# A change to a kernel

A Trainium2 kernel in raw Bass. Each change is traced through the code before it is run; then its result is given, and at the end why.

## The inputs

From the reference program:

~~~python
D_MODEL = 1024
BATCH = 1
SEQ = 512
DEPTH = 4
N_MIXERS = 3
N_A = (DEPTH + 2) // 3
N_B = (DEPTH + 1) // 3
N_C = DEPTH // 3
D_RNN = 1280
A_HEADS = 16
A_HEAD_DIM = D_RNN // A_HEADS
A_CONV = 4
LRU_C = 8.0
D_SGU = D_MODEL
SGU_CHUNK = 128
SGU_GROUPS = 8
SGU_GROUP_DIM = D_SGU // SGU_GROUPS
D_CONV = D_MODEL
C_CONV = 3
D_FF = 4 * D_MODEL
EPS = 1e-6
DEPTH_2 = 1
HEAD_DIM = 64
RWKV_HEADS = 16
RWKV_DIM = RWKV_HEADS * HEAD_DIM
DECAY_LORA = 64
AAA_LORA = 64
GATE_LORA = 160
GN_EPS = HEAD_DIM * 1e-5
RWKV_IN = 3 * RWKV_DIM + DECAY_LORA + AAA_LORA + GATE_LORA
DIL_GROUPS = ((128, 1), (512, 4), (2048, 16))
HEADS_PER_GROUP = 4
ATTN_HEADS = 3 * HEADS_PER_GROUP
ATTN_DIM = ATTN_HEADS * HEAD_DIM
ATTN_OUT_DIM = HEADS_PER_GROUP * HEAD_DIM
IN_SPLITS = (RWKV_DIM, RWKV_DIM, RWKV_DIM, DECAY_LORA, AAA_LORA, GATE_LORA,
             ATTN_DIM, ATTN_DIM, ATTN_DIM, D_MODEL, D_MODEL)
N_IN = RWKV_IN + 3 * ATTN_DIM + 2 * D_MODEL
MEM_LEN = 256
XATTN_HEADS = 4
def setup_inputs(seed=0):
    out = dict(first_inputs(seed))
    for name, value in second_inputs(seed + 1).items():
        if name != "x":
            out[name + "_2"] = value
    return out
def setup_inputs(seed=0):
    import zlib
    import numpy as np
    out = dict(_drawn_inputs(seed))
    spreads = {}
    factors = {'a_gate_a_b': 3.317,
     'norm_mix_g_2': 4.253,
     'a0_2': 4.094,
     'gn_w_2': 8.0,
     'gn_b_2': 8.0,
     'norm_x_g_2': 8.0,
     'norm_mem_g_2': 8.0,
     'norm_ffn_g_2': 11.236,
     'norm_final_g_2': 7.452}
    for name, (base, spread) in spreads.items():
        noise = np.random.default_rng([zlib.crc32(name.encode()), seed]).standard_normal(out[name].shape)
        drawn = base * np.exp(spread * noise) if base else spread * noise
        out[name] = __import__('jax').numpy.asarray(drawn.astype(out[name].dtype))
    for name, factor in factors.items():
        out[name] = (out[name] * factor).astype(out[name].dtype)
    return out
~~~

## The kernel

This version passes the check below. Parts that the changes do not touch are left out, as marked.

~~~python
import math
from contextlib import ExitStack
import concourse.bass as bass
from concourse import mybir
ALU = mybir.AluOpType
ACT = mybir.ActivationFunctionType
AX = mybir.AxisListType
F32 = mybir.dt.float32
F32R = mybir.dt.float32r
P = 128
T = 512
D = 1024
ND = D // P
FF = 4 * D
DRNN = 1280
NR = DRNN // P
HDA = 80
EPS = 1e-6
LOG_DECAY = math.exp(-0.5)
GN_EPS = 64 * 1e-5
CH = 64
NC = T // CH
NH2 = 8
# ... lines 24 to 29 stand in the diff
        self.name, self.w, self.groups, self.upg, self.kb, self.col, self.row0 = name, w, groups, upg, kb, col, row0
        self.rhs, self.kind, self.period, self.swap, self.n, self.only1, self.hook = rhs, kind, period, swap, n, only1, hook
class At:
    def __init__(self, st, i, c, half):
        self.j, self.st, self.c, self.i, self.half_i = i + c, st, c, i, half
    def unit(self, s):
        return self.i * self.st.upg + (self.st.u0 + self.c * self.st.upg + s)
    def slot(self, s):
# ... lines 38 to 40 left out
    def group(self):
        return self.i + (self.st.g0 + self.c)
# ... lines 43 to 59 left out
def build(nc, a, out):
# ... lines 61 to 64 left out
    def pers(name, shape, dt=F32):
        n = 4
        for s in shape[1:]:
# ... lines 68 to 70 left out
        return nc.alloc_sbuf_tensor_at(name, shape, dt, offset=off)
# ... lines 72 to 77 left out
    XH_AT = used[0]
# ... lines 79 to 83 left out
    rs = pers("rs", [P, T])
    acc = pers("acc", [P, T])
    tmp = pers("tmp", [P, 2, T + 8])
# ... lines 87 to 91 left out
    c8 = pers("c8", [P, 2, 2 * NR])
    ARENA = used[0]
    LIMIT = nc.sbuf_top
    def at(name, kib, shape, dt=F32, base_at=None):
        n = 4
        for s in shape[1:]:
            n *= s
        off = (ARENA if base_at is None else base_at) + int(kib * KIB)
        assert base_at is not None or off + n <= LIMIT, (name, off + n, LIMIT)
        return nc.alloc_sbuf_tensor_at(name, shape, dt, offset=off)
    hh = at("hh", 0, [P, 16, T], F32R)
    hl = at("hl", 32, [P, 16, T], F32R)
    yh = at("yh", 40, [P, NR, T], F32R)
    yl = at("yl", 60, [P, NR, T], F32R)
    xtok = at("xtok", 0, [P, 4, D])
    rows = at("rows", 16, [P, 4, P])
    ga = at("ga", 0, [P, NR, T])
# ... lines 109 to 116 stand in the diff
    wsT = at("wsT", 32, [P, 8, P])
    wsr = at("wsr", 36, [P, 8, P])
    vtok = at("vtok", 80, [P, 2, 4, P])
    sbrow = at("sbrow", 84, [1, 8 * P])
    gcs = at("gcs", 0, [P, 2, T])
    pc = at("pc", 4, [P, 2, T + 8])
    cv = at("cv", 9, [P, 2, T])
    qT = at("qT", 0, [P, 6, T])
    kT = at("kT", 12, [P, 6, T])
# ... lines 126 to 147 left out
    XT_AT = XH_AT - 16 * KIB
    rt = at("rt", 0, [P, 8, T], base_at=XT_AT)
    ck = {n_: at("c" + n_, 2 * i_, [P, NH2, CH], base_at=XH_AT) for i_, n_ in enumerate(["X", "Z", "Yt", "W0", "U", "ST"])}
    Vt, Bt, Kt, TM = ([at(f"c{n_}{i_}", 2 * k_ + (12, 8)[i_], [P, NH2, CH], base_at=(XH_AT, XT_AT)[i_]) for i_ in range(2)]
                      for k_, n_ in enumerate(["Vt", "Bt", "Kt", "TM"]))
    TLB, TLK = ([at(f"{n_}{i_}", 4 * k_ + (20, 0)[i_], [P, NH2, 2, CH], base_at=(XH_AT, XT_AT)[i_]) for i_ in range(2)]
                for k_, n_ in enumerate(["TLB", "TLK"]))
    mk = at("mk", 28, [P, 8, CH], base_at=XH_AT)
    i64 = at("i64", 30.25, [P, CH], base_at=XH_AT)
    srci = at("srci", 30.5, [P, CH], mybir.dt.int32, base_at=XH_AT)
    tgti = at("tgti", 30.75, [P, CH], mybir.dt.int32, base_at=XH_AT)
    inta = at("inta", 31, [P, CH], mybir.dt.int32, base_at=XH_AT)
    intb = at("intb", 31.25, [P, CH], mybir.dt.int32, base_at=XH_AT)
    srcf = at("srcf", 31.5, [P, CH], base_at=XH_AT)
    tgtf = at("tgtf", 31.75, [P, CH], base_at=XH_AT)
    gl = at("gl", 0, [P, 16, T], base_at=XH_AT)
# ... lines 164 to 179 left out
    ps = [ctx.enter_context(nc.psum_tensor(f"ps{i}", [P, T], F32)) for i in range(8)]
# ... lines 181 to 187 left out
    evac = sem("tiles_evacuated")
# ... lines 189 to 194 left out
    chain = sem("vector_chain")
    S = {}
    def s(name):
        if name not in S:
            S[name] = sem(name)
        return S[name]
# ... lines 201 to 203 left out
    def stage(name, *args, **kw):
        st = Stage(name, *args, **kw)
        st.u0, st.g0, st.a0, st.q0, st.t0, st.n0 = (count[k] for k in "ugaqtn")
        st.norm = (count["q"], count["n"] - 1)
        back = {"x": ND, "h": 16, "y": 5 * st.upg if st.upg == 2 else ND + 2 * (name == "merge"), "m": None}[st.rhs]
        st.need0 = count["t"] - back if (st.hook or st.rhs in "hy") and back else None
        st.s0 = 8 * count["n"]
        st.nosplit = name in ("l3_mlp_down1", "ffn_down1")
        st.loop = st.kind in ("relu", "resid", "fin", "gelu", "sigm", "scale", "gelusq")
        tiles = 2 * st.groups
        if st.nosplit:
            st.kind = "last"
        count["u"] += st.groups * st.upg
        count["g"] += st.groups
        count["a"] += {"relu": tiles, "fin": tiles, "gelu": tiles, "gelusq": tiles, "sigm": tiles, "spill": tiles, "y": tiles}.get(st.kind, 0) + kw.get("extra_a", 0)
        count["q"] += {"relu": tiles, "fin": tiles + 1, "last": tiles + 1, "gelusq": tiles + 1}.get(st.kind, 0)
        count["t"] += {"relu": tiles, "fin": tiles}.get(st.kind, 0)
        count["n"] += {"fin": 1, "last": 1, "gelusq": 1}.get(st.kind, 0)
        if st.nosplit:
            st.kind = "fin"
        stages[name] = st
        order.append(st)
        return st
# ... lines 227 to 230 left out
    lin = lambda c0: (lambda j: j * 256 + c0)
# ... lines 232 to 240 left out
    def mlp(name, w1, w2, g):
        for h in range(2):
            stage(f"{name}_up{h}", w1, 8, 1, 8, lin(h * 2048), kind="relu", hook=h == 0)
            stage(f"{name}_down{h}", w2, 4, 2, 8, lin(0), row0=h * 16, rhs="h", kind="fin" if h else "resid")
            stages[f"{name}_down{h}"].gain = g
    for l in range(4):
        kind, j = l % 3, l // 3
# ... lines 248 to 254 stand in the diff
            stage(f"l{l}_v", a["b_w_in"][0], 4, 1, 8, lin(D), kind="gelusq", hook=True)
            stage(f"l{l}_u", a["b_w_in"][0], 4, 1, 8, lin(0), kind="gelu")
            tiles_split(f"l{l}_mix", ND)
            stage(f"l{l}_out", a["b_w_out"][0], 4, 1, 8, lin(0), rhs="y", kind="fin")
        else:
            stage(f"l{l}_in", a["c_w_in"][0], 12, 1, 8, lambda j: [1, 2, 0][j % 3] * D + j // 3 * 256, kind="conv3", hook=True)
            tiles_split(f"l{l}_mix", ND)
            stage(f"l{l}_out", a["c_w_out"][0], 4, 1, 8, lin(0), rhs="y", kind="fin")
# ... lines 263 to 269 left out
    stage("q", w2nd, 3, 1, 8, lin(Q0), kind="scale", hook=True)
    stage("k", w2nd, 3, 1, 8, lin(Q0 + 768), kind="scale")
    stage("v", w2nd, 3, 1, 8, lin(Q0 + 1536), kind="tok", swap=True)
    stage("gates", w2nd, 8, 1, 8, lin(Q0 + 2304), kind="spill")
    stage("lora", w2nd, 2, 1, 8, lambda j: [3 * D, 3 * D + 32][j], kind="lora")
    stage("rkv", w2nd, 12, 1, 8, lambda j: j % 3 * D + j // 3 * 256, kind="rkv")
    tiles_split("ysplit", ND + 2)
    stage("merge", None, 8, 1, None, lin(0), rhs="y", kind="merge")
    tiles_split("msplit", ND)
    stage("out2", a["w_out_2"][0], 4, 1, 8, lin(0), rhs="y", kind="fin").gain = G_X
    stage("wq", a["xa_wq_2"][0], 4, 1, 8, lin(0), kind="scale", hook=True)
    stage("memk", a["xa_wkv_2"][0], 4, 1, 8, lin(0), rhs="m", kind="memk", n=MEM)
    stage("memv", a["xa_wkv_2"][0], 4, 1, 8, lin(D), rhs="m", kind="memv", swap=True)
    tiles_split("xsplit", ND)
    stage("xo", a["xa_wo_2"][0], 4, 1, 8, lin(0), rhs="y", kind="fin").gain = G_FFN
# ... lines 285 to 288 left out
    def weights(st, j, su):
        if st.kind == "merge":
            return (a["p_rwkv_2"][0], 0, 8, j // 2 * 256) if j % 2 == 0 else (a["p_attn_2"][0], 0, 2, j // 2 * 256)
        return st.w, st.row0 + su * st.kb, st.kb, st.col(j)
# ... lines 293 to 314 left out
    def pe_stage(pe, st):
        ops = srcs[st.rhs]
        need = (lambda k: st.need0 + k + 1) if st.need0 is not None else None
        def body(p, first):
            banks = [ps[2 * p.pair()], ps[2 * p.pair() + 1]]
            pe.wait_ge(evac, p.group() * 2 + 2)
            for su in range(st.upg):
# ... lines 322 to 326 left out
                if st.swap:
                    nt = 4 if st.rhs == "x" else 2
                    for tt in range(nt):
                        bank = banks[tt // (nt // 2)]
                        o = bank[:, tt % (nt // 2) * 256:tt % (nt // 2) * 256 + 256]
                        for k in range(kb):
                            if need and tt == 0 and p.c == 0:
                                pe.wait_ge(split, need(k))
                            for n_, (wt, oi) in enumerate(terms):
# ... lines 336 to 340 left out
                for k in range(kb):
# ... lines 342 to 346 left out
                    for mt in mts:
                        for n_, (wt, oi) in enumerate(terms):
# ... lines 349 to 362 left out
    def act_norm(act, n):
        act.wait_ge(ssum, n[1] + 1)
        nc.scalar.activation(sd[:, 0], ps[4][:], ACT.Sqrt, scale=1.0 / D, bias=small[:, 0:1]).then_inc(rooted, 1)
# ... lines 366 to 369 left out
    def link(ins):
        links[0] += 1
        ins.then_inc(chain, 1)
        nc.vector.wait_ge(chain, links[0])
    def col(k, c):
        return prm[k][:, c:c + 1]
    def gaincol(st, t):
        return prm[0][:, bass.ds(t + st.gain, 1)]
    def act_stage(act, st, dest=None, fn=None, custom=None):
        def body(p, first):
            split_next(act_split, act, p, st)
            if first:
                act_norm(act, st.norm)
            if custom:
                custom(p)
            for mt in range(2):
                t = p.j * 2 + mt
                if custom or st.kind in ("scale", "resid", "conv4", "tok", "memk", "memv"):
                    continue
                act.wait_ge(evac, p.group() * 2 + 5 + mt)
                if st.kind in ("fin", "gelusq"):
                    act.wait_ge(pooled, p.i * 2 + (st.q0 + 2 * p.c + mt))
                act.wait_ge(evac, 1)
                if st.kind == "relu":
                    nc.scalar.activation(hh[:, bass.ds(t, 1)], tmp[:, mt:mt + 1, 0:T], ACT.Square).then_inc(acted, 1)
                elif st.kind == "fin":
                    if not st.nosplit:
                        nc.scalar.activation(xh[:, bass.ds(t, 1)], x[:, bass.ds(t, 1)], ACT.Copy,
                                             scale=gaincol(st, t)).then_inc(acted, 1)
                    nc.scalar.activation(sq[:, mt:mt + 1], x[:, bass.ds(t, 1)], ACT.Square).then_inc(squared, 1)
                elif st.kind == "gelusq":
                    nc.scalar.activation(dest[:, bass.ds(t, 1)], tmp[:, mt:mt + 1, 0:T], fn).then_inc(acted, 1)
                    act.wait_ge(acted, p.i * 2 + (st.a0 + 2 * p.c + mt + 3))
                    nc.scalar.activation(sq[:, mt:mt + 1], dest[:, bass.ds(t, 1)], ACT.Square).then_inc(squared, 1)
                elif st.kind in ("gelu", "sigm"):
                    nc.scalar.activation(dest[:, bass.ds(t, 1)], tmp[:, mt:mt + 1, 0:T], fn).then_inc(acted, 1)
        run_groups(act, st, body)
    def pool_stage(pool, st):
        if st.kind not in ("relu", "fin", "gelusq"):
            return
        if st.kind in ("fin", "gelusq"):
            pool_norm_start(pool, st.n0)
        def body(p, first):
            for mt in range(2):
                if st.kind == "relu":
                    pool.wait_ge(evac, p.group() * 2 + 5 + mt)
                    nc.gpsimd.tensor_tensor(hf[:, mt], tmp[:, mt, 0:T], tmp[:, mt, 0:T], ALU.mult).then_inc(pooled, 1)
                else:
                    pool.wait_ge(squared, p.i * 2 + (st.s0 + 2 * p.c + mt + 1))
                    pool.wait_ge(pooled, p.i * 2 + (st.q0 + 2 * p.c + mt + 1))
                    nc.gpsimd.tensor_tensor(acc[:], acc[:], sq[:, mt], ALU.add).then_inc(pooled, 1)
# ... lines 421 to 425 left out
    def dve_stage(dve, st, dest=None, custom=None):
        def body(p, first):
            split_next(dve_split, dve, p, st)
            if first:
                dve_norm(dve, st.norm)
            dve.wait_ge(units, p.unit(st.upg - 1) + 3)
            b = 2 * p.pair()
            t0 = p.j * 2
            if custom:
                custom(p, b)
            elif st.kind == "relu":
                for mt in range(2):
                    nc.vector.scalar_tensor_tensor(out=tmp[:, mt, 0:T], in0=ps[b + mt][:], scalar=0.0, in1=rs[:],
                                                   op0=ALU.max, op1=ALU.mult).then_inc(evac, 1)
                for mt in range(2):
                    dve.wait_ge(acted, p.i * 2 + (st.a0 + 2 * p.c + mt + 3))
                    dve.wait_ge(pooled, p.i * 2 + (st.q0 + 2 * p.c + mt + 1))
                    t = t0 + mt
                    nc.vector.tensor_tensor(hl[:, bass.ds(t, 1)], hf[:, mt:mt + 1], hh[:, bass.ds(t, 1)],
                                            ALU.subtract).then_inc(split, 1)
            elif st.kind in ("resid", "fin"):
                for mt in range(2):
                    xt = x[:, bass.ds(t0 + mt, 1)]
                    nc.vector.tensor_tensor(xt, xt, ps[b + mt][:].rearrange("p (a n) -> p a n", a=1),
                                            ALU.add).then_inc(evac, 1)
                if st.kind == "fin" and not st.nosplit:
                    for mt in range(2):
                        t = t0 + mt
                        dve.wait_ge(acted, p.i * 2 + (st.a0 + 2 * p.c + mt + 3))
                        nc.vector.scalar_tensor_tensor(out=xl[:, bass.ds(t, 1)], in0=x[:, bass.ds(t, 1)],
                                                       scalar=gaincol(st, t), in1=xh[:, bass.ds(t, 1)],
                                                       op0=ALU.mult, op1=ALU.subtract).then_inc(split, 1)
            elif st.kind in ("gelu", "sigm", "gelusq", "spill"):
                for mt in range(2):
                    dve.wait_ge(acted, p.i * 2 + (st.a0 + 2 * p.c + mt + 1))
                    nc.vector.tensor_tensor(tmp[:, mt, 0:T], ps[b + mt][:], rs[:], ALU.mult).then_inc(evac, 1)
            elif st.kind == "scale":
                for mt in range(2):
                    nc.vector.tensor_tensor(dest[:, bass.ds(t0 + mt, 1)],
                                            ps[b + mt][:].rearrange("p (a n) -> p a n", a=1),
                                            rs[:].rearrange("p (a n) -> p a n", a=1), ALU.mult).then_inc(evac, 1)
        run_groups(dve, st, body)
# ... lines 468 to 477 left out
    GAB, GXB, LAM, CCONV, W0C, A0C, KKC, KAC = 0, 20, 40, 60, 84, 92, 100, 108
# ... lines 479 to 493 left out
    N_ROW_DMAS = sum(len(r) for r in prm_rows)
    def pool_init(pool):
        pool.sem_inc(lower, 2)
        pool.sem_inc(units, 2)
        pool.sem_inc(evac, 4)
# ... lines 499 to 514 left out
    def pool_squares(pool, norm):
        q0, n = norm[0], norm[1]
        pool_norm_start(pool, n)
        for t in range(ND):
            pool.wait_ge(squared, 8 * n + t + 1)
            pool.wait_ge(pooled, q0 + t + 1)
            nc.gpsimd.tensor_tensor(acc[:], acc[:], sq[:, t % 2], ALU.add).then_inc(pooled, 1)
# ... lines 522 to 535 left out
    def act_resplit(act, norm, g, first):
        q0, n, a0, _ = norm
        for t in range(ND):
            act.wait_ge(s("x_set"), first + t + 1)
            nc.scalar.activation(xh[:, t], x[:, t], ACT.Copy, scale=col(0, g + t)).then_inc(acted, 1)
# ... lines 541 to 543 left out
    def dve_lower(dve, norm, g, t):
        dve.wait_ge(acted, norm[2] + t + 3)
        nc.vector.scalar_tensor_tensor(out=xl[:, t], in0=x[:, t], scalar=col(0, g + t), in1=xh[:, t],
# ... lines 547 to 558 left out
    def act_init(act):
# ... lines 560 to 562 left out
        nc.scalar.activation(small[:, 24:44], small[:, 4:24], ACT.Exp, scale=-1.0).then_inc(s("lambda_exp"), 1)
    def dve_softplus(dve):
        lam = prm[2][:, LAM:LAM + 20]
        lab, e, z, z2, q = (small[:, 4:24], small[:, 24:44], small[:, 44:64], c8[:, 0], c8[:, 1])
# ... lines 567 to 570 left out
        link(nc.vector.tensor_scalar(z, e, 2.0, None, ALU.add))
# ... lines 572 to 574 left out
        link(nc.vector.tensor_scalar(q, z2, 1.0 / 21, 1.0 / 19, ALU.mult, ALU.add))
        for k in range(17, 0, -2):
            link(nc.vector.tensor_tensor(q, q, z2, ALU.mult))
            link(nc.vector.tensor_scalar(q, q, 1.0 / k, None, ALU.add))
        link(nc.vector.tensor_tensor(q, q, z, ALU.mult))
        link(nc.vector.tensor_scalar(z, lam, -1.0, 0.0, ALU.mult, ALU.max))
        link(nc.vector.scalar_tensor_tensor(out=q, in0=q, scalar=2.0, in1=z, op0=ALU.mult, op1=ALU.add))
        link(nc.vector.tensor_scalar(z2, q, -8.0, None, ALU.mult))
        link(nc.vector.tensor_scalar(q, q, 8.0, None, ALU.mult))
        nc.vector.tensor_copy(small[:, 4:5], q[:, 0:1]).then_inc(s("c8_ready"), 1)
    alinks = [0]
    def alink(ins):
        alinks[0] += 1
        ins.then_inc(s("scalar_chain"), 1)
        nc.scalar.wait_ge(s("scalar_chain"), alinks[0])
    plinks = [0]
    def plink(ins):
        plinks[0] += 1
        ins.then_inc(s("pool_chain"), 1)
        nc.gpsimd.wait_ge(s("pool_chain"), plinks[0])
    def act_upper(act, name, t, f, src=None, to=None):
        act.wait_ge(s(name + "_y"), src if src is not None else t + 1)
        nc.scalar.activation((yh if to is None else to)[:, t], f, ACT.Copy).then_inc(acted, 1)
# ... lines 598 to 630 stand in the diff
            if p.c == 0:
                for mt in range(2):
                    link(nc.vector.memset(xpad[:, mt, 0:3], 0.0))
            for mt in range(2):
                t = 2 * p.j + mt
                w = lambda k: col(1, CONVW + (j * 4 + k) * NR + t)
                nc.vector.tensor_tensor(xpad[:, mt, 3:3 + T], ps[b + mt][:], rs[:], ALU.mult).then_inc(evac, 1)
                nc.vector.wait_ge(evac, p.group() * 2 + 5 + mt)
                link(nc.vector.tensor_scalar(xc[:, t], xpad[:, mt, 3:3 + T], w(3), col(1, CONVB + j * NR + t), ALU.mult, ALU.add))
                for k in (2, 1):
                    link(nc.vector.scalar_tensor_tensor(out=xc[:, t], in0=xpad[:, mt, k:k + T], scalar=w(k), in1=xc[:, t],
                                                        op0=ALU.mult, op1=ALU.add))
                nc.vector.scalar_tensor_tensor(out=xc[:, t], in0=xpad[:, mt, 0:T], scalar=w(0), in1=xc[:, t],
                                               op0=ALU.mult, op1=ALU.add).then_inc(s(n + "_xc"), 1)
                nc.vector.wait_ge(s(n + "_xc"), t + 1)
        return custom
    def pe_a(pe, l):
# ... lines 648 to 683 stand in the diff
            dve.wait_ge(s(n + "_exp"), t + 1)
# ... lines 685 to 700 stand in the diff
    def pool_b(pool):
        pool.wait_ge(s("ws_landed"), 16)
        nc.gpsimd.affine_select(out=wsr[:], in_=wsr[:], compare_op=ALU.is_ge, fill=0.0, base=0,
                                pattern=[[0, 8], [-1, P]], channel_multiplier=1).then_inc(s("ws_masked"), 1)
    def pe_b(pe, norm):
        pe.wait_ge(s("ws_masked"), 1)
        for g in range(8):
# ... lines 708 to 727 left out
    def act_b(act, norm):
        act_norm(act, norm)
        for g in range(8):
# ... lines 731 to 735 left out
            if g:
                act_upper(act, "l1", g - 1, uu[:, g - 1])
        act_upper(act, "l1", 7, uu[:, 7])
    def dve_b(dve, norm):
# ... lines 740 to 745 left out
        for g in range(8):
            nc.vector.scalar_tensor_tensor(out=vv[:, g], in0=vv[:, g], scalar=col(0, G_B + g), in1=rs[:],
                                           op0=ALU.mult, op1=ALU.mult).then_inc(s("v_normed"), 1)
        for g in range(9):
# ... lines 750 to 752 left out
            if g:
                dve.wait_ge(s("l1_y"), g)
                dve_lower_y(dve, "l1_mix", g - 1, uu[:, g - 1])
    def dve_conv3(p, b):
        which, t0 = p.j % 3, p.j // 3 * 2
# ... lines 758 to 760 left out
        for mt in range(2):
            t = t0 + mt
            w = lambda k: col(2, CCONV + k * 8 + t)
            if which == 0:
                nc.vector.tensor_tensor(gcs[:, mt], ps[b + mt][:], rs[:], ALU.mult).then_inc(evac, 1)
            elif which == 1:
                nc.vector.tensor_tensor(tmp[:, mt, 0:T], ps[b + mt][:], rs[:], ALU.mult).then_inc(evac, 1)
                nc.vector.wait_ge(evac, p.group() * 2 + 5 + mt)
                link(nc.vector.tensor_tensor(pc[:, mt, 2:2 + T], tmp[:, mt, 0:T], gcs[:, mt], ALU.mult))
                link(nc.vector.tensor_scalar(cv[:, mt], pc[:, mt, 2:2 + T], w(2), None, ALU.mult))
                for k in (1, 0):
                    link(nc.vector.scalar_tensor_tensor(out=cv[:, mt], in0=pc[:, mt, k:k + T], scalar=w(k), in1=cv[:, mt],
                                                        op0=ALU.mult, op1=ALU.add))
            else:
                nc.vector.tensor_tensor(tmp[:, mt, 0:T], ps[b + mt][:], rs[:], ALU.mult).then_inc(evac, 1)
                nc.vector.wait_ge(evac, p.group() * 2 + 5 + mt)
                nc.vector.tensor_tensor(cv[:, mt], cv[:, mt], tmp[:, mt, 0:T], ALU.mult).then_inc(s("l2_y"), 1)
                nc.vector.wait_ge(s("l2_y"), t + 1)
                dve_lower_y(nc.vector, "l2_mix", t, cv[:, mt])
    def act_conv3(p):
        if p.j % 3 == 2:
            for mt in range(2):
                t = p.j // 3 * 2 + mt
                act_upper(nc.scalar, "l2", t, cv[:, mt])
# ... lines 785 to 789 left out
    def dve_dist(dve):
        dve.wait_ge(s("dist_iota"), 1)
        link(nc.vector.tensor_scalar(d0[:], distf[:], 0.0, NEG, ALU.is_lt, ALU.mult))
        link(nc.vector.tensor_tensor(d0[:], d0[:], distf[:], ALU.add))
        link(nc.vector.tensor_scalar(distf[:], distf[:], 128.0, NEG, ALU.is_gt, ALU.mult))
        link(nc.vector.tensor_tensor(dist[:, 0], d0[:], distf[:], ALU.add))
        for g, m in ((1, 3), (2, 15)):
# ... lines 797 to 799 left out
            link(nc.vector.tensor_tensor(dist[:, g], d0[:], distf[:], ALU.add))
    MIDPREV = (stages["mid"][0], stages["mid"][1] - 1)
    def dve_mid(dve):
        dve_norm(dve, MIDPREV)
        for t in range(ND):
            nc.vector.scalar_tensor_tensor(out=x[:, t], in0=x[:, t], scalar=col(0, G_FIN + t), in1=rs[:],
# ... lines 806 to 809 left out
    def dve_tok(p, b):
        for tt in range(4):
            ins = nc.vector.tensor_scalar(vt[:, tt, p.j * 256:p.j * 256 + 256], ps[b + tt // 2][:, tt % 2 * 256:tt % 2 * 256 + 256],
                                          rscol[:, tt:tt + 1], None, ALU.mult)
            if tt % 2:
                ins.then_inc(evac, 1)
    def pe_rscol(pe):
        pe.wait_ge(evac, stages["q"].g0 * 2 + 6)
# ... lines 818 to 832 left out
    def pe_attn(pe):
        pe.wait_ge(evac, (stages["v"].g0 + 3) * 2 + 4)
        def scores(n):
            h, i = combos[n]
            lo = 64 * (h % 2)
# ... lines 838 to 865 left out
    def dve_attn(dve):
        def score(n):
# ... lines 868 to 872 left out
            for g, k0, at_ in segs:
                w = (i + 1 - k0) * P
                x0 = k0 * P + P * (3 - i)
                ins = nc.vector.scalar_tensor_tensor(out=sc[:, n % 2, at_:at_ + w], in0=dist[:, g, x0:x0 + w],
# ... lines 877 to 884 left out
        for n, (h, i) in enumerate(combos):
            if n + 1 < 16:
                score(n + 1)
            _, width = segments(i)
# ... lines 889 to 895 left out
    def act_attn(act):
        def exp(n):
            _, width = segments(combos[n][1])
            act.wait_ge(s("at_max"), n + 1)
            nc.scalar.activation(sc[:, n % 2, 0:width], sc[:, n % 2, 0:width], ACT.Exp, scale=0.125,
                                 bias=stat[:, 2 + n % 2:3 + n % 2], accum_out=den[:, n % 2:n % 2 + 1]).then_inc(s("at_exp"), 1)
# ... lines 902 to 913 left out
    def act_gates(p):
        act = nc.scalar
        for mt in range(2):
            t = 2 * p.j + mt
            act.wait_ge(evac, p.group() * 2 + 5 + mt)
            if t >= 2:
                act.wait_ge(s(f"gate_stored{mt}"), 16 * (t // 2))
            act.activation(gsp[:, mt], tmp[:, mt, 0:T], ACT.Sigmoid).then_inc(acted, 1)
            act.wait_ge(acted, stages["gates"].a0 + t + 3)
            act.dma_start(gate_spill[t], gsp[:, mt]).then_inc(s(f"gate_stored{mt}"), 16)
    def shift(p, b, mt, mu, dest, done=None):
        nc.vector.tensor_tensor(tmp[:, mt, 1:T + 1], ps[b + mt][:], rs[:], ALU.mult).then_inc(evac, 1)
        nc.vector.wait_ge(evac, p.group() * 2 + 5 + mt)
        link(nc.vector.tensor_tensor(hf[:, mt], tmp[:, mt, 0:T], tmp[:, mt, 1:T + 1], ALU.subtract))
        ins = nc.vector.scalar_tensor_tensor(out=dest, in0=hf[:, mt], scalar=col(3, mu), in1=tmp[:, mt, 1:T + 1],
# ... lines 929 to 933 left out
    def dve_lora(p, b):
# ... lines 935 to 943 left out
        else:
            nc.vector.memset(small[:, 44:45], 0.0).then_inc(evac, 1)
            shift(p, b, 1, MU + 26, gd[:, 1], "lora_shifted")
    def act_lora(p):
        act = nc.scalar
        if p.j == 0:
            act.wait_ge(s("lora_shifted"), 1)
            act.activation(wda[0:64], wda[0:64], ACT.Tanh).then_inc(s("lora_ready"), 1)
            act.wait_ge(s("lora_shifted"), 2)
            act.activation(gd[:, 0], gd[:, 0], ACT.Sigmoid).then_inc(s("lora_ready"), 1)
        else:
            act.wait_ge(s("lora_shifted"), 3)
            act.activation(gd[:, 1], gd[:, 1], ACT.Sigmoid).then_inc(s("lora_ready"), 1)
# ... lines 957 to 973 left out
    def act_pair(act, q):
        k = rt[:, 2 + q % 2]
        act.wait_ge(s("pair_lora"), q + 1)
        act.activation(T1, ps[4][:], ACT.Sigmoid, bias=col(2, W0C + q)).then_inc(s("pair_gates"), 1)
        act.activation(T4, ps[5][:], ACT.Sigmoid, bias=col(2, A0C + q)).then_inc(s("pair_gates"), 1)
        act.wait_ge(s("pair_start"), q + 1)
        act.activation(T6, k, ACT.Square, scale=col(2, KKC + q)).then_inc(s("pair_kk"), 1)
        act.wait_ge(s("pair_cum"), q + 1)
        act.activation(T5, T2, ACT.Exp, scale=-LOG_DECAY).then_inc(s("pair_exp"), 1)
        act.activation(T3, T3, ACT.Exp, scale=-LOG_DECAY).then_inc(s("pair_exp"), 1)
        act.wait_ge(s("pair_exp"), 3 * q + 2)
        act.activation(T2, T2, ACT.Exp, scale=LOG_DECAY).then_inc(s("pair_exp"), 1)
# ... lines 986 to 1003 left out
        link(nc.vector.scalar_tensor_tensor(out=T6, in0=k, scalar=col(2, KKC + q), in1=T1, op0=ALU.mult, op1=ALU.mult))
# ... lines 1005 to 1009 left out
        link(nc.vector.scalar_tensor_tensor(out=T4, in0=T4, scalar=1.0, in1=k, op0=ALU.add, op1=ALU.mult))
# ... lines 1011 to 1018 left out
        which, jj = p.j % 3, p.j // 3
# ... lines 1020 to 1022 left out
        for mt in range(2):
# ... lines 1024 to 1176 left out
    def dve_chunks(dve):
# ... lines 1178 to 1181 left out
        def masked(dst, banks):
            for g in range(2):
                ins = nc.vector.tensor_tensor(half(dst, g), ps[banks[g]][:].rearrange("p (q a n) -> p q a n", q=4, a=2), pair, ALU.mult)
            return ins
        def prepare(c):
# ... lines 1187 to 1193 left out
            for g in range(2):
                if c:
                    dve.wait_ge(s("ck_u"), 2 * c)
                nc.vector.tensor_tensor(half(Z, g), half(TM[0], g), bc(i64[:], 4), ALU.add).then_inc(s(f"ck_z{g}"), 1)
# ... lines 1198 to 1201 left out
        for c in range(NC):
            for g in range(2):
                dve.wait_ge(s(f"ck_inv{g}"), 6 * c + 1)
                nc.vector.tensor_tensor(half(X, g), half(b3(ZB[g]), g), bc(i64[:], 4), ALU.add).then_inc(s(f"ck_x{g}"), 1)
            for l in range(1, 6):
                if l < 5:
                    nc.vector.tensor_tensor(TM[(l + 1) % 2][:], TLB[c % 2][:, :, 0], bc(mk[:, 3 + l], NH2), ALU.mult)
                for g in range(2):
                    dve.wait_ge(s(f"ck_inv{g}"), 6 * c + l + 1)
                    if l < 5:
                        nc.vector.tensor_tensor(half(X, g), half(X, g), half(b3(XB[g]), g), ALU.add).then_inc(s(f"ck_x{g}"), 1)
                    nc.vector.tensor_tensor(half(Z, g), half(Z, g), half(b3(ZB[g]), g), ALU.add).then_inc(s(f"ck_z{g}"), 1)
# ... lines 1214 to 1235 left out
    def act_heads(act):
        for q in range(ND):
# ... lines 1238 to 1240 left out
            act.activation(gns[:, 0], ps[5][:], ACT.Sqrt, scale=1.0 / 64, bias=small[:, 1:2]).then_inc(s("hd_root"), 1)
# ... lines 1242 to 1275 left out
    def dve_merge(p, b):
# ... lines 1277 to 1279 left out
        for mt in range(2):
            t = p.j // 2 * 2 + mt
            if p.j % 2 == 0:
                dve.tensor_tensor(mg[:, t], ps[b + mt][:], gl[:, t], ALU.mult).then_inc(evac, 1)
            else:
                if mt == 0:
                    dve.wait_ge(evac, p.group() * 2 + 4)
                dve.tensor_tensor(gl[:, t], ps[b + mt][:], gl[:, ND + t], ALU.mult).then_inc(evac, 1)
                dve.wait_ge(evac, p.group() * 2 + 5 + mt)
                dve.tensor_tensor(mg[:, t], mg[:, t], gl[:, t], ALU.add).then_inc(s("msplit_y"), 1)
# ... lines 1290 to 1309 left out
    def act_mem(act):
# ... lines 1311 to 1314 left out
        act.activation(msq[:, 2:4], msq[:, 0:2], ACT.Sqrt, scale=1.0 / D, bias=small[:, 0:1]).then_inc(s("mem_root"), 1)
        for t in range(ND):
            act.wait_ge(s("mem_turned"), t + 1)
            act.activation(mh[:, t], ps[4 + t % 2][:, 0:MEM], ACT.Copy, scale=col(0, G_MEM + t)).then_inc(s("mem_upper"), 1)
# ... lines 1319 to 1327 left out
    def dve_memk(p, b):
        for mt in range(2):
            nc.vector.tensor_copy(kx[:, 2 * p.j + mt], ps[b + mt][:, 0:MEM]).then_inc(evac, 1)
    def dve_memv(p, b):
        for tt in range(2):
            nc.vector.tensor_copy(vx[:, tt, p.j * 256:p.j * 256 + 256], ps[b + tt][:, 0:256]).then_inc(evac, 1)
    def pe_cross(pe):
        pe.wait_ge(evac, (stages["memv"].g0 + 4) * 2 + 4)
# ... lines 1336 to 1345 left out
        for n in range(16):
# ... lines 1347 to 1355 left out
            if i == 3:
# ... lines 1357 to 1359 left out
                for ct in range(2):
                    for t in range(2):
                        c0 = h * 256 + ct * P
# ... lines 1363 to 1445 left out
    def act_second(act):
# ... lines 1447 to 1449 left out
        act_stage(act, G["k"])
        act_stage(act, G["v"])
        act_attn(act)
        act_stage(act, G["gates"], custom=act_gates)
        act_stage(act, G["lora"], custom=act_lora)
        act_stage(act, G["rkv"], custom=act_rkv)
        act_chunks(act)
        act_heads(act)
        act_stage(act, G["merge"], custom=lambda p: None)
        act_msplit(act)
        act_stage(act, G["out2"])
        act_stage(act, G["wq"])
        act_mem(act)
        act_stage(act, G["memk"])
        act_stage(act, G["memv"])
        act_cross(act)
        act_stage(act, G["xo"])
        for h in range(2):
            act_stage(act, G[f"ffn_up{h}"])
            act_stage(act, G[f"ffn_down{h}"])
    def dve_second(dve):
        dve_mid(dve)
        nc.vector.memset(small[:, 45:46], 0.0).then_inc(s("dist_free"), 1)
        dve_stage(dve, G["q"], qT)
        dve_rscol(dve)
        dve_stage(dve, G["k"], kT)
        dve_stage(dve, G["v"], custom=dve_tok)
        dve_dist(dve)
        dve_attn(dve)
        dve_stage(dve, G["gates"])
        dve_stage(dve, G["lora"], custom=dve_lora)
        dve_stage(dve, G["rkv"], custom=dve_rkv)
# ... lines 1482 to 1484 left out
        dve_stage(dve, G["merge"], custom=dve_merge)
        dve_msplit(dve)
        dve_stage(dve, G["out2"])
        dve_stage(dve, G["wq"], qx)
        dve_mem(dve)
        dve_stage(dve, G["memk"], custom=dve_memk)
        dve_stage(dve, G["memv"], custom=dve_memv)
        dve_cross(dve)
        dve_stage(dve, G["xo"])
        for h in range(2):
            dve_stage(dve, G[f"ffn_up{h}"])
            dve_stage(dve, G[f"ffn_down{h}"])
# ... lines 1497 to 1508 left out
    def dve_final(dve):
        dve_norm(dve, final_norm)
        for t in range(ND):
            nc.vector.scalar_tensor_tensor(out=fo[:, t], in0=x[:, t], scalar=col(0, G_OUT + t), in1=rs[:],
# ... lines 1513 to 1525 left out
    G = stages
# ... lines 1527 to 1531 left out
    def _(sp):
# ... lines 1533 to 1540 left out
    def _(pool):
# ... lines 1542 to 1546 left out
                pool_stage(pool, G["l1_v"])
                pool_b(pool)
            pool_stage(pool, G[f"l{l}_out"])
            pool_mlp(pool, f"l{l}_mlp")
        pool_second(pool)
    @block.tensor
    def _(pe):
        pe_init(pe)
# ... lines 1555 to 1562 stand in the diff
                pe_b(pe, G["l1_u"].norm)
            else:
                pe_stage(pe, G["l2_in"])
            pe_stage(pe, G[f"l{l}_out"])
            for h in range(2):
                pe_stage(pe, G[f"l{l}_mlp_up{h}"])
                pe_stage(pe, G[f"l{l}_mlp_down{h}"])
        pe_second(pe)
        pe_final(pe)
    @block.scalar
    def _(act):
        act_split(act, At(order[0], 0, 0, 0), 0)
        act_init(act)
# ... lines 1576 to 1583 stand in the diff
                act_b(act, G["l1_u"].norm)
            else:
                act_stage(act, G["l2_in"], custom=act_conv3)
            act_stage(act, G[f"l{l}_out"])
            for h in range(2):
                act_stage(act, G[f"l{l}_mlp_up{h}"])
                act_stage(act, G[f"l{l}_mlp_down{h}"])
        act_second(act)
        act_final(act)
    @block.vector
    def _(dve):
        dve_split(dve, At(order[0], 0, 0, 0), 0)
        dve_init(dve)
        dve_softplus(dve)
# ... lines 1598 to 1605 stand in the diff
                dve_b(dve, G["l1_u"].norm)
            else:
                dve_stage(dve, G["l2_in"], custom=dve_conv3)
            dve_stage(dve, G[f"l{l}_out"])
            for h in range(2):
                dve_stage(dve, G[f"l{l}_mlp_up{h}"])
                dve_stage(dve, G[f"l{l}_mlp_down{h}"])
        dve_second(dve)
# ... lines 1614 to 1626 stand in the diff
    from concourse.bass_utils import run_bass_kernel_spmd
# ... lines 1628 to 1634 stand in the diff
    build(nc, aps, out)
    r = run_bass_kernel_spmd(nc, [arrays], core_ids=[0])
    return r.results[0]["out"]
~~~

## The check

Each version is built for the chip and then run in the instruction-level simulator with its race detector on. The run must end, and the outputs must be finite and agree with the reference within bounds. A version can fail by a data race, a semaphore race, a deadlock, NaN or inf, wrong values, a read of memory that it has not written, or a refusal by the build. The simulator fills memory that was never written with NaN and refuses most reads of bytes that still belong to an earlier tile.

## Change 1, to the kernel above

~~~diff
--- before.py
+++ after.py
@@ -24,6 +24,7 @@
 MEM = 256
 NEG = 1e30
 KIB = 1024
+BAND = [(i, o) for o in range(5) for i in range(o * P // HDA * HDA // P, -(-(-(-(o + 1) * P // HDA) * HDA) // P))]
 class Stage:
     def __init__(self, name, w, groups, upg, kb, col, row0=0, rhs="x", kind="plain", period=None, swap=False,
                  n=T, only1=False, hook=False):
@@ -109,8 +110,8 @@
     xc = at("xc", 20, [P, NR, T])
     ra = at("ra", 40, [P, NR, T])
     ig = at("ig", 60, [P, NR, T])
-    gw = at("gw", 80, [P, 2, 13, P])
-    th = at("th", 0, [P, NR, T], base_at=XH_AT)
+    gw = at("gw", 80, [P, len(BAND), 2, P])
+    th = ga
     xpad = at("xpad", 60, [P, 2, T + 8])
     vv = at("vv", 0, [P, ND, T])
     uu = at("uu", 16, [P, ND, T])
@@ -248,7 +249,7 @@
         if kind == 0:
             w = a["a_w_in"][j]
             stage(f"l{l}_branch", w, 5, 1, 8, lin(DRNN), kind="conv4", hook=True)
-            stage(f"l{l}_gate", w, 5, 1, 8, lin(0), kind="gelu")
+            stage(f"l{l}_gate", w, 5, 1, 8, lin(0), kind="agate")
             tiles_split(f"l{l}_mix", NR)
             stage(f"l{l}_out", a["a_w_out"][j], 4, 2, 5, lin(0), rhs="y", kind="fin")
         elif kind == 1:
@@ -598,33 +599,18 @@
     def dve_lower_y(dve, name, t, f):
         dve.wait_ge(acted, stages[name][1] + t + 3)
         nc.vector.tensor_tensor(yl[:, t], f, yh[:, t], ALU.subtract).then_inc(split, 1)
-    band = [(i, o) for o in range(5) for i in range(o * P // HDA * HDA // P, -(-(-(-(o + 1) * P // HDA) * HDA) // P))]
-    assert len(band) == 13
-    def band_pieces(h):
-        def cuts(lo):
-            b = [lo] + [m for m in range(P, 5 * P, P) if lo < m < lo + HDA] + [lo + HDA]
-            return list(zip(b, b[1:]))
-        for r0, r1 in cuts(h * HDA):
-            for c0, c1 in cuts(h * HDA):
-                yield band.index((r0 // P, c0 // P)), r0, r1, c0, c1
     def pool_a(pool, l):
-        j = l // 3
         n = f"l{l}"
-        nc.gpsimd.memset(gw[:], 0.0).then_inc(s(n + "gw_zero"), 1)
-        pool.wait_ge(s(n + "gw_zero"), 1)
         for grp in range(2):
-            if grp:
-                pool.wait_ge(s(n + "_band"), 5)
-            for g, w in enumerate((a["a_gate_a_w"], a["a_gate_x_w"])):
-                for h in range(8):
-                    for blk, r0, r1, c0, c1 in band_pieces(h):
-                        b = h * HDA
-                        pool.dma_start(gw[r0 % P:r0 % P + r1 - r0, g, blk, c0 % P:c0 % P + c1 - c0],
-                                       w[j, grp * 8 + h, r0 - b:r1 - b, c0 - b:c1 - b]).then_inc(s(f"{n}_gw{grp}"), 16)
+            for o in range(5):
+                if grp:
+                    pool.wait_ge(s(n + "_band"), o + 1)
+                mine = [b for b, (_, oo) in enumerate(BAND) if oo == o]
+                bs = slice(mine[0], mine[-1] + 1)
+                pool.dma_start(gw[:, bs], a["gate_band"][l // 3, grp, :, bs]).then_inc(s(f"gates_landed{o}"), 16)
         for t in range(NR):
-            pool.wait_ge(s(n + "_exp"), t + 1)
+            pool.wait_ge(s(n + "_gates"), 2 * t + 2)
             nc.gpsimd.tensor_tensor(ig[:, t], ig[:, t], xc[:, t], ALU.mult).then_inc(s(n + "_gated"), 1)
-    N_PIECES = 2 * sum(1 for h in range(8) for _ in band_pieces(h))
     def dve_conv4(l):
         n, j = f"l{l}", l // 3
         def custom(p, b):
@@ -648,36 +634,34 @@
         n = f"l{l}"
         for t in range(NR):
             grp, o = t // 5, t % 5
-            if o == 0:
-                pe.wait_ge(s(f"{n}_gw{grp}"), 16 * N_PIECES)
-            if t == 0:
-                pe.wait_ge(s(n + "_xc"), NR)
+            pe.wait_ge(s(f"gates_landed{o}"), 16 * (2 * (l // 3) + grp + 1))
+            pe.wait_ge(s(n + "_xc"), 5 * grp + 5)
             if t >= 2:
                 pe.wait_ge(s(n + "_gates"), 2 * (t - 1))
-            mine = [(b, i) for b, (i, oo) in enumerate(band) if oo == o]
+            mine = [(b, i) for b, (i, oo) in enumerate(BAND) if oo == o]
             for g in range(2):
                 for m, (b, i) in enumerate(mine):
-                    last = nc.tensor.matmul(ps[4 + 2 * (t % 2) + g][:], gw[:, g, b], xc[:, 5 * grp + i],
+                    last = nc.tensor.matmul(ps[4 + 2 * (t % 2) + g][:], gw[:, b, g], xc[:, 5 * grp + i],
                                             start=m == 0, stop=m == len(mine) - 1)
             last.then_inc(s(n + "_band"), 1)
     def act_a(act, l):
         n, j = f"l{l}", l // 3
-        for t in range(NR):
-            act.wait_ge(s(n + "_band"), t + 1)
-            b = 4 + 2 * (t % 2)
-            nc.scalar.activation(ra[:, t], ps[b][:], ACT.Sigmoid, bias=col(2, GAB + j * NR + t)).then_inc(s(n + "_gates"), 1)
-            nc.scalar.activation(ig[:, t], ps[b + 1][:], ACT.Sigmoid, bias=col(2, GXB + j * NR + t)).then_inc(s(n + "_gates"), 1)
-        act.wait_ge(s("c8_ready"), 1)
-        for t in range(NR):
-            act.wait_ge(s(n + "_gates"), 2 * t + 2)
-            k = j * NR + t
-            alink(nc.scalar.activation(th[:, t], ra[:, t], ACT.Tanh, scale=c8[:, 1, k:k + 1]))
-            nc.scalar.activation(ra[:, t], ra[:, t], ACT.Exp, scale=c8[:, 0, k:k + 1]).then_inc(s(n + "_exp"), 1)
+        for t0 in range(0, NR, 2):
+            for t in (t0, t0 + 1):
+                act.wait_ge(s(n + "_band"), t + 1)
+                b = 4 + 2 * (t % 2)
+                nc.scalar.activation(ra[:, t], ps[b][:], ACT.Sigmoid, bias=col(2, GAB + j * NR + t)).then_inc(s(n + "_gates"), 1)
+                nc.scalar.activation(ig[:, t], ps[b + 1][:], ACT.Sigmoid, bias=col(2, GXB + j * NR + t)).then_inc(s(n + "_gates"), 1)
+            if t0 == 0:
+                act.wait_ge(s("c8_ready"), 1)
+            for t in (t0, t0 + 1):
+                act.wait_ge(s(n + "_gates"), 2 * t + 2)
+                k = j * NR + t
+                alink(nc.scalar.activation(th[:, t], ra[:, t], ACT.Tanh, scale=c8[:, 1, k:k + 1]))
+                nc.scalar.activation(ra[:, t], ra[:, t], ACT.Exp, scale=c8[:, 0, k:k + 1]).then_inc(s(n + "_exp"), 1)
         for t in range(NR):
             act.wait_ge(s(n + "_var"), t + 1)
             nc.scalar.activation(th[:, t], th[:, t], ACT.Sqrt).then_inc(s(n + "_root"), 1)
-        for t in range(NR):
-            act_upper(act, n, t, ga[:, t])
     def dve_a(dve, l):
         n = f"l{l}"
         for t in range(NR):
@@ -685,16 +669,51 @@
             link(nc.vector.tensor_tensor(tmp[:, t % 2, 0:T], ra[:, t], ra[:, t], ALU.mult))
             nc.vector.scalar_tensor_tensor(out=th[:, t], in0=tmp[:, t % 2, 0:T], scalar=1.0, in1=th[:, t],
                                            op0=ALU.add, op1=ALU.mult).then_inc(s(n + "_var"), 1)
-        for t in range(NR + 1):
-            if t < NR:
-                dve.wait_ge(s(n + "_root"), t + 1)
-                dve.wait_ge(s(n + "_gated"), t + 1)
-                link(nc.vector.tensor_tensor(th[:, t], th[:, t], ig[:, t], ALU.mult))
-                link(nc.vector.tensor_tensor_scan(xc[:, t], ra[:, t], th[:, t], 0.0, ALU.mult, ALU.add))
+        for t in range(NR):
+            dve.wait_ge(s(n + "_root"), t + 1)
+            dve.wait_ge(s(n + "_gated"), t + 1)
+            nc.vector.tensor_tensor(ig[:, t], th[:, t], ig[:, t], ALU.mult).then_inc(s(n + "_u"), 1)
+    def act_gate(l):
+        n = f"l{l}"
+        def custom(p):
+            for mt in range(2):
+                t = 2 * p.j + mt
+                nc.scalar.wait_ge(evac, p.group() * 2 + 5 + mt)
+                nc.scalar.activation(ga[:, t], tmp[:, mt, 0:T], ACT.Gelu_apprx_tanh).then_inc(s(n + "_gelu"), 1)
+            for t in range(2 * p.j - 2, 2 * p.j):
+                if t >= 0:
+                    act_upper(nc.scalar, n, t, ga[:, t])
+            if p.j == 4:
+                for t in (8, 9):
+                    act_upper(nc.scalar, n, t, ga[:, t])
+        return custom
+    def dve_gate(l):
+        n = f"l{l}"
+        def outputs(ts):
+            for t in ts:
+                nc.vector.wait_ge(s(n + "_gelu"), t + 1)
+                nc.vector.wait_ge(s(n + "_h"), t + 1)
                 nc.vector.tensor_tensor(ga[:, t], xc[:, t], ga[:, t], ALU.mult).then_inc(s(n + "_y"), 1)
-            if t:
-                dve.wait_ge(s(n + "_y"), t)
-                dve_lower_y(dve, n + "_mix", t - 1, ga[:, t - 1])
+        def lowers(ts):
+            for t in ts:
+                dve_lower_y(nc.vector, n + "_mix", t, ga[:, t])
+        def custom(p, b):
+            j = p.j
+            for mt in range(2):
+                if j:
+                    nc.vector.wait_ge(s(n + "_gelu"), 2 * j - 1 + mt)
+                nc.vector.tensor_tensor(tmp[:, mt, 0:T], ps[b + mt][:], rs[:], ALU.mult).then_inc(evac, 1)
+            if j:
+                outputs((2 * j - 2, 2 * j - 1))
+            for t in (2 * j, 2 * j + 1):
+                nc.vector.wait_ge(s(n + "_u"), t + 1)
+                nc.vector.tensor_tensor_scan(xc[:, t], ra[:, t], ig[:, t], 0.0, ALU.mult, ALU.add).then_inc(s(n + "_h"), 1)
+            if j:
+                lowers((2 * j - 2, 2 * j - 1))
+            if j == 4:
+                outputs((8, 9))
+                lowers((8, 9))
+        return custom
     def sp_b(sp):
         sp.dma_start(wsr[:], a["b_w_s"][0].rearrange("g t s -> t g s")).then_inc(s("ws_landed"), 16)
         sp.dma_start(sbrow[:], a["b_s_bias"][0].rearrange("(a g) t -> a (g t)", a=1)).then_inc(s("sb_landed"), 16)
@@ -1555,8 +1574,8 @@
         for l in range(4):
             if l % 3 == 0:
                 pe_stage(pe, G[f"l{l}_branch"])
+                pe_a(pe, l)
                 pe_stage(pe, G[f"l{l}_gate"])
-                pe_a(pe, l)
             elif l == 1:
                 pe_stage(pe, G["l1_v"])
                 pe_stage(pe, G["l1_u"])
@@ -1576,8 +1595,8 @@
         for l in range(4):
             if l % 3 == 0:
                 act_stage(act, G[f"l{l}_branch"])
-                act_stage(act, G[f"l{l}_gate"], ga, ACT.Gelu_apprx_tanh)
                 act_a(act, l)
+                act_stage(act, G[f"l{l}_gate"], custom=act_gate(l))
             elif l == 1:
                 act_stage(act, G["l1_v"], vv, ACT.Gelu_apprx_tanh)
                 act_stage(act, G["l1_u"], uu, ACT.Gelu_apprx_tanh)
@@ -1598,8 +1617,8 @@
         for l in range(4):
             if l % 3 == 0:
                 dve_stage(dve, G[f"l{l}_branch"], custom=dve_conv4(l))
-                dve_stage(dve, G[f"l{l}_gate"])
                 dve_a(dve, l)
+                dve_stage(dve, G[f"l{l}_gate"], custom=dve_gate(l))
             elif l == 1:
                 dve_stage(dve, G["l1_v"])
                 dve_stage(dve, G["l1_u"])
@@ -1614,13 +1633,25 @@
         dve_final(dve)
     ctx.close()
 _INS = [
-    "x", "norm_mix_g", "norm_mlp_g", "final_norm_g", "a_w_in", "a_conv_w", "a_conv_b", "a_gate_a_w", "a_gate_a_b",
-    "a_gate_x_w", "a_gate_x_b", "a_lambda", "a_w_out", "b_w_in", "b_norm_g", "b_w_s", "b_s_bias", "b_w_out",
+    "x", "norm_mix_g", "norm_mlp_g", "final_norm_g", "a_w_in", "a_conv_w", "a_conv_b", "gate_band", "a_gate_a_b",
+    "a_gate_x_b", "a_lambda", "a_w_out", "b_w_in", "b_norm_g", "b_w_s", "b_s_bias", "b_w_out",
     "c_w_in", "c_conv_w", "c_w_out", "mlp_w1", "mlp_w2", "mem_2", "norm_mix_g_2", "w_in_2", "shift_mu_2", "w0_2",
     "w2_2", "a0_2", "a2_2", "g2_2", "k_k_2", "k_a_2", "r_k_2", "gn_w_2", "gn_b_2", "p_rwkv_2", "p_attn_2", "w_out_2",
     "norm_x_g_2", "norm_mem_g_2", "xa_wq_2", "xa_wkv_2", "xa_wo_2", "norm_ffn_g_2", "ffn_w1_2", "ffn_w2_2",
     "norm_final_g_2",
 ]
+def pack_gates(inputs):
+    import numpy as np
+    w = np.stack([np.asarray(inputs["a_gate_a_w"]), np.asarray(inputs["a_gate_x_w"])])
+    layers, n = w.shape[1], 5 * P
+    full = np.zeros((2, layers, 2, n, n), w.dtype)
+    for h in range(16):
+        b = h % 8 * HDA
+        full[:, :, h // 8, b:b + HDA, b:b + HDA] = w[:, :, h]
+    packed = np.zeros((layers, 2, P, len(BAND), 2, P), w.dtype)
+    for b, (i, o) in enumerate(BAND):
+        packed[:, :, :, b] = full[:, :, :, i * P:i * P + P, o * P:o * P + P].transpose(1, 2, 3, 0, 4)
+    return packed
 def kernel(**inputs):
     import numpy as np
     import concourse.bacc as bacc
@@ -1628,7 +1659,7 @@
     nc = bacc.Bacc("TRN2", target_bir_lowering=False, num_devices=1)
     arrays, aps = {}, {}
     for name in _INS:
-        v = np.ascontiguousarray(inputs[name])
+        v = np.ascontiguousarray(pack_gates(inputs) if name == "gate_band" else inputs[name])
         arrays[f"in_{name}"] = v
         aps[name] = nc.dram_tensor(f"in_{name}", v.shape, mybir.dt.from_np(v.dtype), kind="ExternalInput").ap()
     out = nc.dram_tensor("out", (1, T, D), F32, kind="ExternalOutput").ap()
~~~

### Trace

1. Hunks in order.
 - `BAND` becomes a module-level list.
 - `gw` becomes `[P, len(BAND), 2, P]` at 80 KiB; `th` becomes an alias of `ga` (0 KiB) instead of sitting at `XH_AT`.
 - The gate stage's kind becomes `"agate"`.
 - `pool_a` loads a packed `gate_band`, one DMA per `(grp, o)`, on `gates_landed{o}`; its product with `xc` now waits on `_gates`.
 - `pe_a` swaps its wait on `_xc` from `NR` at t=0 to `5 * grp + 5`, and indexes `gw[:, b, g]`.
 - `act_a` interleaves sigmoids and Tanh/Exp in pairs.
 - `dve_a` stops at `_u`; scan, output and lower part move to `dve_gate`; Gelu and upper part move to `act_gate`.
 - PE, ACT and DVE now run part a before the gate stage.
 - `_INS` and `pack_gates` build the new DRAM input.

2. `BAND`. For o=0, i runs over range(0, 2); o=1: 80//128=0 to ceil(320/128)=3, so 3; o=2: 240//128=1 to ceil(400/128)=4, so 3; o=3: 320//128=2 to ceil(560/128)=5, so 3; o=4: 480//128=3 to 5, so 2. The sum is 13, as the removed assert had it. `gw` is 13·2·128·4 = 13312 bytes, the same as before. Blocks of one o are adjacent, so `slice(mine[0], mine[-1]+1)` is exact.

3. Packing. `full` is (2, layers, 2, 640, 640). Fixing i and o blocks gives (gate, layer, grp, 128, 128); `transpose(1, 2, 3, 0, 4)` gives (layer, grp, row, gate, col), which matches `packed[:, :, :, b]`, of shape (layers, 2, P, 2, P). The device reads `gw[:, b, g]` as [row, col], the stationary layout used before. Absent blocks are zero from `np.zeros`, which replaces the removed memset.

4. `gates_landed{o}`. Layer 0: grp 0 brings 16 and grp 1 brings 32; layer 3 brings 48 and 64. PE waits for `16 * (2*(l//3) + grp + 1)`: 16, 32, 48, 64. The grp 1 DMA for o waits for `_band` ≥ o+1, which needs PE past its wait for grp 0, so the two DMAs of one layer never share a semaphore in flight. The overwrite of `gw[:, bs]` also follows the matmuls that read it.

5. Counters for kind `"agate"`. It is absent from the `a`, `q`, `t` and `n` tables and from `st.loop`. `act_gate` increments `acted` only through `act_upper`, ten times, and `tiles_split(f"l{l}_mix", NR)` stands for those. Gelu goes to `_gelu` instead. `dve_lower_y` waits for `stages[name][1] + t + 3`; with the Gelu increments gone from both sides the count agrees. The stage is not looped, so `p.j` is a plain integer in `if j` and in `range`.

6. `th = ga`. Is anything live there? ACT writes `th[:, t]` in `act_a`; DVE reads it last for `_u`. Gelu then writes `ga[:, t]` after a gate-stage `evac`, which DVE issues after all ten `_u` products, and the Vector queue is strict FIFO. The move is also needed, since `xh` must now survive for the gate matmuls. Nothing found.

7. `yh` over `ra` (both 40 KiB) and `yl` over `ig` (both 60 KiB), all `[P, NR, T]`, so tile t lies on tile t. At j=1 DVE makes outputs 0 and 1 (after `_h` ≥ 1, 2), ACT writes `yh[:, 0]`, and scans 2 and 3 read `ra[:, 2]`, `ra[:, 3]`. Tile 0's scan was complete before `_y` reached 1. The lower part of tile 0 lands on `ig[:, 0]`, already scanned. At j=4, outputs 6,7, scans 8,9, lowers 6,7, then outputs and lowers 8,9. Each tile is consumed before its bytes are reused.

8. PSUM. The gate stage follows `pe_a` and `pe_stage` picks `ps[2 * p.pair()]`; the range of `pair` is left out. `pe_a` uses banks 4 to 7. `ps[4]` was read by `act_norm` before `rs`, and `_xc` needs `rs`. No conflict appears in printed lines.

9. The weakened wait on `_xc`. Does xc ≥ 5 cover more than the `xc` tiles read? grp 0 reads `xc` tiles 0 to 4, so the operands are covered. The old wait for `NR` at t=0 also said that the whole convolution had finished. What else does the convolution touch? `xpad = at("xpad", 60, [P, 2, T + 8])`: 2·520·4 = 4160 bytes from 60 KiB. `ig = at("ig", 60, ...)`: `ig[:, 0]` is bytes 0..2047 from the same base and `ig[:, 1]` is 2048..4095. `xpad[:, 0]` is 0..2079 and `xpad[:, 1]` is 2080..4159. They overlap.

10. Running it for l=0. The branch's last group is p.j=4. DVE waits `units` ≥ its unit + 3, so it starts `xpad[:, 0, 3:515]` for tile 8 only after PE has finished group 4's matmuls. PE, after those same matmuls, enters `pe_a` at t=0: `gates_landed0` ≥ 16 and `_xc` ≥ 5. `_xc` may stand at 5 to 8 already. PE runs the four matmuls of o=0 and increments `_band` to 1. ACT in `act_a`, t=0, waits `_band` ≥ 1 and writes `ig[:, 0]`, the bytes of `xpad[:, 0]`. DVE may be writing tile 8 there or reading it for taps 3, 2, 1, 0.

11. Can another wait order them? ACT's `act_stage` body for kind `conv4` has custom None and `continue`s, with no `evac` wait. `split_next(act_split, ...)` is left out, but it prepares weights and DVE's `_xc` for tiles 8 and 9 comes at the end of its last body. `c8_ready` is awaited only after the sigmoids of t=0 and t=1, and it is incremented before the branch stage anyway. `_gates` is waited for at t ≥ 2. The wait for all ten `_xc` comes at t=5, after `ig[:, 0]` to `ig[:, 4]` may have been written. No printed line orders them.

12. Other effects of the same order. Pool's product on `ig[:, 0]` after `_gates` ≥ 2 also reads and writes bytes of `xpad` while DVE may still convolve. If timing falls badly, the convolution of tiles 8 and 9 or the gate values are corrupted as well.

13. Weighing. Packing, counts and aliases of `th`, `yh` and `yl` hold. The fault is the lost `_xc` ≥ 10: ACT's `ig[:, 0]` against DVE's `xpad` of the last convolution group, with both released by the same PE group. It comes in the first layer, before any output comparison. The forecast is a data race in SBUF, with wrong values only as its consequence.

Verdict before the run: it fails with a data race (chance of passing: 7 in 100).

### Result

The version failed with a data race.

~~~text
RaceCondition: Single-core race (core 0)
WRITE(ig_77) without proper synchronization with prior op READ(xpad_79) which is DVE instruction #103, but this WRITE is only synchronized with DVE instructions through #90.
Prior Instruction I-21689 : DVE TensorScalarPtr wait:S[tiles_evacuated]>=13 out=[dt.float32@xc_75_set+4096:[[5120, 128], [1, 512]]] in=[dt.float32@xpad_79_set+3:[[1040, 128], [1, 512]], dt.float32@prm1_63_set+38:[[128, 128], [1, 1]], dt.float32@prm1_63_set+88:[[128, 128], [1, 1]]] op0=AluOpType.mult reverse0=False op1=AluOpType.add reverse1=False apply_transpose=False is_tensor_scalar_addr=False is_scalar_tensor_tensor=False is_tensor_tensor_scan=False negate_second_output=False  update:S[vector_chain]++1
Current Instruction I-17225 : ACT Activation out=[dt.float32@ig_77_set:[[5120, 128], [1, 512]]] in=[dt.float32@ps5_set:[[512, 128], [1, 512]], dt.float32@prm2_64_set+20:[[128, 128], [1, 1]], 1, 0] func=ActivationFunctionType.Sigmoid  update:S[l0_gates]++1
~~~

## Trying a fix

Steps 9 to 11 name the fault: ACT's Sigmoid write of `ig_77` against the read of `xpad_79` by DVE instruction #103, where ACT is ordered only through #90. ACT has to wait for `_xc` ≥ `NR`; waiting there leaves PE's early gate matmuls untouched.

~~~diff
--- before.py
+++ after.py
@@ -647,4 +647,5 @@
     def act_a(act, l):
         n, j = f"l{l}", l // 3
+        act.wait_ge(s(n + "_xc"), NR)
         for t0 in range(0, NR, 2):
             for t in (t0, t0 + 1):
~~~

The tenth `_xc` increment follows the last tap of the last `xpad` tile, so every sigmoid into `ig`, and Pool's product behind `_gates`, comes after the convolution. DVE reaches that count without needing ACT's gates, so no cycle arises, and both layers get the wait. The remaining risk is a second fault in the moved gate stage or the left-out `split_next`; the printed counts and the aliases of `th`, `yh` and `yl` recount correctly. Chance of passing: 85 in 100.

The patched version passed the check.

The patched version passed the check and was not run on a chip. The wait cures the fault. PE's matmuls are not all "untouched": only t=0 and t=1 can still run early, since t=2 waits for `_gates` >= 2. What is given up is the overlap of ACT's first sigmoids with the convolution's end. Placing the wait between the first `ra` and `ig` sigmoids would free the `ra` one; no run tested that.

## Why change 1 failed

Before the change, two things each kept every write of `ig` behind the last read of `xpad`. One was `pe.wait_ge(s(n + "_xc"), NR)` at t=0. The other was the gate stage ahead of `act_a`, in which ACT waited for `evac` increments that DVE makes after the convolution. Change 1 removed both.

The deciding rule, that engines are ordered only by semaphores, comes from the Trainium skill's overview ("The Big Picture"); by it a chip could overwrite the padded input of tiles 8 and 9, timing permitting (not run).

The trace in hindsight. The forecast was right, and by the real cause. Steps 9 and 10 decided it, and both hold. Step 8 left the range of `pair` open and step 11 assumed what `split_next` does; both rested on left-out lines. The message confirms step 11's conclusion, and the patched version reports no bank conflict. The second hazard, Pool's product on `ig[:, 0]` in step 12, is gone in the patched version, since Pool waits for `_gates`, which ACT now increments only after `_xc` >= 10.

To carry over. When a wait for all tiles is narrowed to those an operand needs, or a stage that also ordered the engines is moved behind, list every buffer the old order also protected, by byte range, including scratch that shares an address with the consumer's outputs.
